# A change to a kernel

A Trainium2 kernel in Tile. Each change is traced through the code before it is run; then its result is given, and at the end why.

## The inputs

From the reference program:

~~~python
D_MODEL = 1024
BATCH = 1
SEQ = 256
DEPTH = 1
SB_WIDTH = D_MODEL // 2
SB_HEAD_DIM = 64
SB_HEADS = SB_WIDTH // SB_HEAD_DIM
SB_BLOCK = 128
HGRN_WIDTH = D_MODEL // 2
HGRN_HEAD_DIM = 128
HGRN_HEADS = HGRN_WIDTH // HGRN_HEAD_DIM
HGRN_CHUNK = 64
N_EXPERTS = 32
TOP_K = 4
D_FF = D_MODEL
SWIGLU_ALPHA = 1.702
SWIGLU_LIMIT = 7.0
EXPERT_BLOCK = 128
DEEPNORM_ALPHA = (2 * DEPTH) ** 0.25
DEEPNORM_BETA = (8 * DEPTH) ** -0.25
LN_EPS = 1e-5
RMS_EPS = 1e-6
IN_SPLITS = (SB_WIDTH, SB_WIDTH, SB_WIDTH, HGRN_WIDTH, HGRN_WIDTH, HGRN_WIDTH, HGRN_WIDTH, D_MODEL, D_MODEL)
IN_WIDTH = sum(IN_SPLITS)
GRID_W = 64
HEAD_DIM = 64
NA_HEADS = D_MODEL // 256
NA_WIDTH = NA_HEADS * HEAD_DIM
NA_KR_MAX = 8
NA_KC = 16
MLA_HEADS = D_MODEL // 128
MLA_NOPE = 64
MLA_ROPE = 32
MLA_V = 64
MLA_Q_RANK = 384
MLA_KV_RANK = 256
MLA_WIDTH = MLA_HEADS * MLA_V
ROPE_THETA = 10000.0
Q_BLOCK = 128
CONV_WIDTH = D_MODEL // 4
CONV_K = 3
D_MIX = NA_WIDTH + MLA_WIDTH + CONV_WIDTH
EPS = 1e-6
def setup_inputs(seed=0):
    out = dict(first_inputs(seed))
    for name, value in second_inputs(seed + 1).items():
        if name != "x":
            out[name + "_2"] = value
    return out
def setup_inputs(seed=0):
    import zlib
    import numpy as np
    out = dict(_drawn_inputs(seed))
    spreads = {}
    factors = {'hgrn_lb_logits': 8.0,
     'hgrn_norm_g': 6.514,
     'router_b': 6.779,
     'expert_b_up': 8.0,
     'expert_b_down': 8.0,
     'norm1_g_2': 3.602,
     'norm2_g_2': 3.8,
     'na_q_g_2': 8.0,
     'na_k_g_2': 8.0,
     'na_rpb_2': 8.0,
     'mla_q_a_g_2': 8.0,
     'mla_kv_a_g_2': 4.115,
     'mla_qn_g_2': 8.0,
     'mla_kn_g_2': 8.0,
     'mla_qr_g_2': 8.0,
     'mla_kr_g_2': 8.0,
     'conv_b_2': 64.0,
     'out_norm_g_2': 3.978}
    for name, (base, spread) in spreads.items():
        noise = np.random.default_rng([zlib.crc32(name.encode()), seed]).standard_normal(out[name].shape)
        drawn = base * np.exp(spread * noise) if base else spread * noise
        out[name] = __import__('jax').numpy.asarray(drawn.astype(out[name].dtype))
    for name, factor in factors.items():
        out[name] = (out[name] * factor).astype(out[name].dtype)
    return out
~~~

## The kernel

This version passes the check below. Parts that the changes do not touch are left out, as marked.

~~~python
import math
from contextlib import ExitStack, contextmanager
import numpy as np
import concourse.bass as bass
import concourse.tile as tile
from concourse import mybir
from concourse._compat import with_exitstack
F32 = mybir.dt.float32
F32R = mybir.dt.float32r
I32 = mybir.dt.int32
AF = mybir.ActivationFunctionType
OP = mybir.AluOpType
PSUM = bass.MemoryType.PSUM
P = 128
T = 256
D = 1024
# ... lines 17 to 21 left out
NE = 32
CAP = 64
def _const_blocks():
# ... lines 25 to 27 left out
    b["ident"] = (s == t)
# ... lines 29 to 33 left out
        same = (s >> l) == (t >> l)
# ... lines 35 to 48 left out
    out, at, off = [], {}, 0
    for k, v in b.items():
        v = np.asarray(v, np.float32)
        out.append(v)
        at[k] = (off, v.shape[1])
        off += v.shape[1]
# ... lines 55 to 85 left out
def rsqrt(nc, dst, ms, eps, t, scale=1.0):
    nc.vector.tensor_scalar(t, ms, scale, eps, op0=OP.mult, op1=OP.add)
    nc.scalar.activation(dst, t, AF.Ln)
    last = nc.scalar.activation(dst, dst, AF.Exp, scale=-0.5)
    nc.vector.tensor_tensor(t, t, dst, op=OP.mult)
    nc.vector.scalar_tensor_tensor(t, t, -0.5, dst, op0=OP.mult, op1=OP.mult)
    return last, nc.vector.scalar_tensor_tensor(dst, t, 1.5, dst, op0=OP.add, op1=OP.mult)
def split(nc, pool, src, tag, hi_eng="act", lo_eng="dve"):
    hi = pool.tile(list(src.shape), F32R, name=tag + "h")
    lo = pool.tile(list(src.shape), F32R, name=tag + "l")
    split_into(nc, hi, lo, src, hi_eng, lo_eng)
    return hi, lo
def split_into(nc, hi, lo, src, hi_eng="act", lo_eng="dve"):
    if hi_eng == "act":
        nc.scalar.activation(hi, src, AF.Copy)
    elif hi_eng == "dve":
        nc.vector.tensor_copy(hi, src)
    else:
        nc.gpsimd.tensor_copy(hi, src)
    e = nc.vector if lo_eng == "dve" else nc.gpsimd
    e.tensor_tensor(lo, src, hi, op=OP.subtract)
# ... lines 107 to 111 left out
def after(tc, *insts):
    with ExitStack() as ctx:
        for i in insts:
            ctx.enter_context(tc.issue_after(i.ins))
        yield
def setup(ctx, tc, A):
    nc = tc.nc
    E = Env()
    E.nc, E.tc = nc, tc
    E.w2, E.turn = None, 0
    E.w = ctx.enter_context(tc.tile_pool(name="w", bufs=NW))
    E.c = ctx.enter_context(tc.tile_pool(name="c", bufs=1))
    nc.scalar.preload_act_table_set("natural_log_exp_and_others")
    E.ident = E.c.tile([P, P], F32, name="ident")
    nc.sync.dma_start(E.ident, A["consts"][:, 0:P])
    E.cols = E.c.tile([P, NCOL], F32, name="cols")
    nc.sync.dma_start(E.cols, A["cols"])
    return E
def colv(E, name, i=0, n=1, r=slice(None)):
    o = COL[name][0] + i
    return E.cols[r, o:o + n]
def unit(E, src):
    nc = E.nc
    if E.w2 is not None:
        i = E.turn % (NW + NW2)
        E.turn += 1
        pool, name = (E.w2, "u2") if i < NW2 else (E.w, "u")
    else:
        pool, name = E.w, "u"
    u = pool.tile(list(src.shape), F32, name=name)
    nc.sync.dma_start(u, src)
    return u
class Weights:
    def __init__(self, E, pool, srcs):
        self.E, self.pool, self.srcs, self.at, self.done, self.units = E, pool, srcs, 0, [], []
    def load(self, n):
        while len(self.units) < min(n, len(self.srcs)):
            self.units.append(unit(self.E, self.srcs[len(self.units)].rearrange("(k p) c -> p k c", p=P)))
    def ahead(self, n, lo_eng="dve"):
        self.load(n)
        while len(self.done) < min(n, len(self.srcs)):
            u = self.units[len(self.done)]
            self.done.append(self.split(u, u.shape[1], (u.shape[1] + 1) // 2, lo_eng))
    def split(self, u, kk, n, lo_eng="dve"):
        parts = [split(self.E.nc, self.pool, u[:, i:min(i + n, kk)], "s", lo_eng=lo_eng) for i in range(0, kk, n)]
        return lambda k, c: tuple(t[:, k % n, c] for t in parts[k // n])
    def __call__(self, src):
        i = self.at
        assert str(src) == str(self.srcs[i])
        self.at += 1
        self.ahead(i + 2)
        return self.done[i]
def row_bcast(E, pool, src, n, name, **kw):
    t = pool.tile([P, n], F32, name=name, **kw)
    E.nc.sync.dma_start(t, bass.AP(tensor=src.tensor, offset=src.offset, ap=[[0, P], [1, n]]))
    return t
class LayerNorm:
# ... lines 169 to 177 stand in the diff
        rs = tm.tile([P, 2, 2], F32, name="lnrs", bufs=1)
        for a in range(2):
            nc.vector.bn_aggr(mv[:, a], self.st[:, a].rearrange("p a b -> p (a b)"))
# ... lines 181 to 189 stand in the diff
        al = ctx.enter_context(tc.tile_pool(name="al", bufs=1))
        sp2 = ctx.enter_context(tc.tile_pool(name="asp", bufs=4))
        tm = ctx.enter_context(tc.tile_pool(name="atm", bufs=2))
        pp = ctx.enter_context(tc.tile_pool(name="aps", bufs=2, space=PSUM))
        ectx = ctx.enter_context(ExitStack())
        ae = ectx.enter_context(tc.tile_pool(name="ae", bufs=1))
        win, sbw, hgw, wo = A["w_in"][0], A["w_branch_sb"][0], A["w_branch_hgrn"][0], A["w_out"][0]
        SQ, SK, SV, HQ, HF, HI, HG, GS, GH = 0, 512, 1024, 1536, 2048, 2560, 3072, 3584, 4608
        cols = lambda t, n, *at: [t[:, i:i + n] for i in at]
        order = cols(win, 256, *(i + j for i in (HF, HQ, HI, SK, SQ, SV, HG) for j in (0, 256)))
        order += cols(win, 256, *range(GS, GS + 1024, 256)) + cols(sbw, 512, 0, 512)
        for i in range(2):
            order += cols(win, 256, GH + 512 * i, GH + 512 * i + 256) + cols(hgw, 512, 512 * i)
        order += cols(wo, 256, *range(0, 1024, 256))
        wsplit = Weights(E, sp2, order)
        xsrc = A["x"][0].rearrange("(a p) d -> p a d", p=P)
        w0src = order[0].rearrange("(k p) c -> p k c", p=P)
        x = E.w.tile([P, 2, D], F32, name="u")
# ... lines 208 to 214 left out
        def turn_x(c):
            ps = pp.tile([P, 2, T], F32, name="one")
            for j in range(2):
                for a in range(2):
                    nc.tensor.transpose(ps[:, j, a * P:(a + 1) * P], x[:, a, (c + j) * P:(c + j + 1) * P], E.ident)
# ... lines 220 to 252 left out
        def sigm(e, ps):
            nc.scalar.activation(e, ps, AF.Exp, scale=-1.0)
            nc.vector.tensor_scalar(e, e, 2.0 ** 62, None, op0=OP.min)
            nc.scalar.activation(e, e, AF.Ln, bias=1.0)
            nc.scalar.activation(e, e, AF.Exp, scale=-1.0)
# ... lines 258 to 261 left out
        nc.vector.tensor_tensor(lg2, lg2, mx[:, None, :].to_broadcast([P, 2, 4]), op=OP.subtract)
# ... lines 263 to 268 left out
        ps = pp.tile([P, 4, P], F32, name="one")
        for h in range(4):
            nc.tensor.matmul(ps[:, h], mx[:, h:h + 1].to_broadcast([P, P]), E.ident, start=(h == 0), stop=(h == 3))
        pl = ps.rearrange("p h t -> p (h t)")
        nc.scalar.activation(lb, pl, AF.Copy)
# ... lines 274 to 298 left out
        def gate_f(i, ps):
            cs = slice(i * 256, (i + 1) * 256)
            e = tm.tile([P, 2, T], F32, name="sg")
            sigm(e, ps)
            bc = lambda r: r[:, None, cs].to_broadcast([P, 2, 256])
            nc.vector.tensor_tensor(e, e, bc(oml), op=OP.mult)
            nc.vector.tensor_tensor(f[:, :, cs], e, bc(lb), op=OP.add)
            g = tm.tile([P, 2, T], F32, name="g", bufs=1)
            nc.scalar.activation(g, f[:, :, cs], AF.Ln)
            split_into(nc, gh[:, :, cs], gl[:, :, cs], g)
            nc.vector.tensor_scalar(f[:, :, cs], f[:, :, cs], -1.0, 1.0, op0=OP.mult, op1=OP.add)
# ... lines 310 to 313 left out
        def turn_k():
            for h in range(0, 4, 2):
                ps = pp.tile([P, 2, T], F32, name="one")
                for j in range(2):
                    for a in range(2):
                        nc.tensor.transpose(ps[:, j, a * P:(a + 1) * P], f[:, a, (h + j) * P:(h + j + 1) * P], E.ident)
                nc.scalar.activation(kT[:, h:h + 2], ps, AF.Copy)
        def copy_n(dst, i, ps):
            nc.scalar.activation(dst[:, :, i * 256:(i + 1) * 256], ps, AF.Copy)
# ... lines 323 to 329 left out
                    ps = pp.tile([P, 4, P], F32, name="one")
# ... lines 331 to 341 left out
        def hg_s(h):
# ... lines 343 to 356 left out
            ps = pp.tile([P, 512], F32, name="one")
            nc.tensor.matmul(ps[:, :P], ex[:, 7, 0:P], ex[:, 7, P:T], start=True, stop=True)
            nc.scalar.activation(sc[:, 1], ps[:, :P], AF.Copy)
# ... lines 360 to 362 left out
            po = pp.tile([P, 512], F32, name="one")
# ... lines 364 to 369 left out
        def hg_n(h):
            pr = pp.tile([P, 512], F32, name="one")
            nc.tensor.matmul(pr[:, :T], meanm, RS[h], start=True, stop=True)
            rs = tm.tile([P, T], F32, name="rs", bufs=1)
            rsqrt(nc, rs, pr[:, :T], 1e-6, RS[h])
            nc.vector.scalar_tensor_tensor(ohT[:, h], ohT[:, h], colv(E, "hng", h), rs, op0=OP.mult, op1=OP.mult)
        Z, S, U = {}, {}, {}
        def st_z(hp):
# ... lines 378 to 386 left out
            nc.scalar.activation(u, u, AF.Exp, scale=-1.0)
            nc.scalar.activation(u, u, AF.Ln, bias=1.0)
# ... lines 389 to 393 left out
        def st_l(hp):
            z, s_ = Z[hp], S[hp]
            for hh in range(2):
                nc.tensor.matmul(z[:, hh, 0:384], K["negtri"], s_[:, hh], start=False, stop=False,
                                 skip_group_check=True)
                nc.tensor.matmul(z[:, hh, P:256], negones, s_[:, hh, 256:384], start=False, stop=True,
                                 skip_group_check=True)
# ... lines 401 to 406 left out
            po = pp.tile([P, 512], F32, name="one")
# ... lines 408 to 417 left out
        levf = unit(E, A["consts"][:, CAT["lev"][0]:])
# ... lines 419 to 428 left out
        nc.scalar.activation(skT[:, 0:2], proj_t(SK), AF.Copy)
# ... lines 430 to 432 left out
        nc.scalar.activation(skT[:, 2:4], proj_t(SK + 256), AF.Copy)
# ... lines 434 to 438 left out
        nc.scalar.activation(sqT[:, 0:2], proj_t(SQ), AF.Copy, scale=0.125)
# ... lines 440 to 442 left out
        nc.scalar.activation(sqT[:, 2:4], proj_t(SQ + 256), AF.Copy, scale=0.125)
# ... lines 444 to 474 left out
        h1 = open_h1()
        al2 = ctx.enter_context(tc.tile_pool(name="al2", bufs=1))
        def mod_step(n=1):
            for _ in range(n):
# ... lines 479 to 485 left out
        def branch(name, oh, ol, i):
            w = wsplit(name[:, i * 512:(i + 1) * 512])
            pss = [pp.tile([P, 2, T], F32, name="pj") for _ in range(2)]
            for j in range(4):
                for k in range(4):
                    mm3(nc, pss[j // 2][:, j % 2], w(k, slice(j * P, (j + 1) * P)), (oh[:, k], ol[:, k]),
                        k + j % 2 == 0, k + j % 2 == 4)
            return pss
        for i in range(2):
            for jj, ps in enumerate(branch(sbw, osh, osl, i)):
# ... lines 496 to 500 left out
        for i in range(2):
# ... lines 502 to 507 left out
            if i == 0:
                x = unit(E, xsrc)
                ln = LayerNorm(E, tm)
            for jj, ps in enumerate(branch(hgw, ogh, ogl, i)):
# ... lines 512 to 516 left out
        X = experts()
# ... lines 518 to 520 left out
        def h_turn(i):
            ps = pp.tile([P, 2, T], F32, name="one")
            for j in range(2):
                for a in range(2):
                    nc.tensor.transpose(ps[:, j, a * P:(a + 1) * P], h1[:, a, (2 * i + j) * P:(2 * i + j + 1) * P],
                                        E.ident)
            hTs[i] = tm.tile([P, 2, T], F32, name="hTr", tag="sg")
            nc.scalar.activation(hTs[i], ps, AF.Copy)
        def h_logit(i):
            for k in (2 * i, 2 * i + 1):
                r = slice(32 * (k % 4), 32 * (k % 4) + 32)
                nc.tensor.matmul(pl[r], X.grw[:, k], hTs[i][:, k % 2], start=(k < 4), stop=(k >= 4),
                                 tile_position=(0, r.start))
        for i in range(4):
            cs = slice(i * 256, (i + 1) * 256)
            w = wsplit(wo[:, cs])
            if i == 3:
                X.load_up(0)
                X.load_up(1, NW + NW2 - 8)
            ps = pp.tile([P, 2, T], F32, name="pj")
            for k in range(8):
                for a in range(2):
# ... lines 543 to 549 stand in the diff
                h_turn(i - 1)
        h_logit(2)
        h_turn(3)
        h_logit(3)
        lt = tm.tile([P, T], F32, name="lt", tag="sg")
        nc.scalar.activation(lt, pl, AF.Copy)
        ps = pp.tile([P, 2, NE], F32, name="pj")
        for a in range(2):
            nc.tensor.matmul(ps[:, a], lt[:, a * P:(a + 1) * P], X.fold, start=(a == 0), stop=(a == 1))
# ... lines 559 to 565 stand in the diff
    for c in range(0, 8, 2):
        ps = pp.tile([P, 2, T], F32, name=tag)
        for j in range(2):
            for a in range(2):
                nc.tensor.transpose(ps[:, j, a * P:(a + 1) * P], src[:, a, (c + j) * P:(c + j + 1) * P], E.ident)
        copy(dst, c, ps)
class Experts:
    def __init__(self, E, A, pool):
        nc = E.nc
        self.E, self.A, self.wup, self.wdn = E, A, A["expert_w_up"][0], A["expert_w_down"][0]
        self.up_u, self.dn_u = {}, {}
        self.rw = pool.tile([P, 8, NE], F32, name="rw")
        nc.sync.dma_start(self.rw, A["router_w"][0].rearrange("(k p) e -> p k e", p=P))
        self.rb = row_bcast(E, pool, A["router_b"], NE, "rb")
        self.lg = pool.tile([P, 2, NE], F32, name="lg")
        self.cr = pool.tile([P, 2, NE], F32, name="cr")
        self.grw = pool.tile([P, 8, NE], F32, name="grw")
        self.bup = pool.tile([NE, 2048], F32, name="bup")
        nc.sync.dma_start(self.bup, A["expert_b_up"][0])
        self.bdn = pool.tile([NE, D], F32, name="bdn")
# ... lines 586 to 593 left out
        self.scan = pool.tile([P, 2, NE], F32, name="scan")
        nc.gpsimd.memset(self.scan, 1.0)
        nc.gpsimd.memset(self.scan[:, :, 0:1], 0.0)
        self.fold = pool.tile([P, NE], F32, name="fold")
        nc.vector.tensor_reduce(self.fold, E.ident.rearrange("p (g e) -> p e g", g=4), op=OP.add,
                                axis=mybir.AxisListType.X)
    def fold_ln(self, pp, tag):
        nc, E = self.E.nc, self.E
        nc.vector.tensor_tensor(self.grw, self.rw, colv(E, "l1g", 0, 8)[:, :, None].to_broadcast([P, 8, NE]),
                                op=OP.mult)
        ps = pp.tile([P, 2, NE], F32, name=tag)
        for k in range(8):
            nc.tensor.matmul(ps[:, 0], self.ones, self.grw[:, k], start=(k == 0), stop=False)
        for k in range(8):
            nc.tensor.matmul(ps[:, 1], colv(E, "l1b", k).to_broadcast([P, P]), self.rw[:, k], start=False,
                             stop=(k == 7))
        nc.vector.tensor_copy(self.cr[:, 0], ps[:, 0])
        nc.vector.tensor_add(self.cr[:, 1], ps[:, 1], self.rb)
    def logits(self, z, ln):
        nc = self.E.nc
        for a in range(2):
            d = self.lg[:, a]
            nc.vector.scalar_tensor_tensor(d, self.cr[:, 0], ln.mu[:, a:a + 1], z[:, a], op0=OP.mult, op1=OP.subtract)
            nc.vector.scalar_tensor_tensor(d, d, ln.nrs[:, a:a + 1], self.cr[:, 1], op0=OP.mult, op1=OP.add)
    def load_up(self, e, n=8):
        u = self.up_u.setdefault(e, [])
        while len(u) < n:
# ... lines 621 to 628 stand in the diff
    m8 = rp.tile([P, 2, 8], F32, name="m8")
    for a in range(2):
        nc.vector.max(m8[:, a], lg[:, a])
    def bc(t):
        return t.to_broadcast([P, 2, NE])
    gt = rp.tile([P, 2, NE], F32, name="gt")
    eq = rp.tile([P, 2, NE], F32, name="eq")
    cur = rp.tile([P, 2, NE], F32, name="cur")
    cnt = rp.tile([P, 2, 1], F32, name="cnt")
    nc.vector.tensor_tensor(gt, lg, bc(m8[:, :, 3:4]), op=OP.is_gt)
    nc.vector.tensor_tensor(eq, lg, bc(m8[:, :, 3:4]), op=OP.is_equal)
    nc.vector.tensor_reduce(cnt, gt, op=OP.add, axis=mybir.AxisListType.X)
    flat = lambda t: t.rearrange("p a e -> p (a e)")
    nc.vector.tensor_tensor_scan(flat(cur), flat(X.scan), flat(eq), 0.0, op0=OP.mult, op1=OP.add)
    sel = rp.tile([P, 2, NE], F32, name="sel")
    nc.vector.tensor_tensor(cur, cur, bc(cnt), op=OP.add)
# ... lines 645 to 648 left out
    ps = pp.tile([P, 3, NE], F32, name="t")
# ... lines 650 to 654 left out
    nc.vector.tensor_tensor(gates, lg, bc(m8[:, :, 0:1]), op=OP.subtract)
    gexp = nc.scalar.activation(gates, gates, AF.Exp)
    with tc.issue_after(gexp.ins):
        nc.scalar.preload_act_table_set("sigmoid_and_others")
# ... lines 659 to 662 left out
    over = rp.tile([P, 2, NE], F32, name="over")
# ... lines 664 to 672 left out
def phase_b(E, A, X, acc):
    nc, tc = E.nc, E.tc
    up_u, dn_u, bup, it = X.up_u, X.dn_u, X.bup, X.it
    with ExitStack() as ctx:
        b1 = ctx.enter_context(tc.tile_pool(name="b1", bufs=1))
        pp = ctx.enter_context(tc.tile_pool(name="bps", bufs=1, space=PSUM))
        R = Env()
        R.hh = hh = b1.tile([P, 2, D], F32R, name="hh")
        R.hl = hl = b1.tile([P, 2, D], F32R, name="hl")
        R.gates = gates = b1.tile([P, 2, NE], F32, name="gates")
        R.pos = pos = b1.tile([P, 2, NE], F32, name="pos")
# ... lines 684 to 687 left out
        for a in range(2):
            for i in range(2):
                c = slice(i * 512, (i + 1) * 512)
                split_into(nc, hh[:, a, c], hl[:, a, c], acc[:, a, c], lo_eng=("dve", "pool")[i])
        def scale_acc():
            lng = row_bcast(E, rp, A["ln1_g"], D, "lng")
            lnb = row_bcast(E, rp, A["ln1_b"], D, "lnb")
            for t in (lng, lnb):
                nc.scalar.activation(t, t, AF.Copy, scale=ALPHA)
            for a in range(2):
                e = nc.vector if a == 0 else nc.gpsimd
                e.tensor_tensor(acc[:, a], acc[:, a], lng, op=OP.mult)
                e.tensor_tensor(acc[:, a], acc[:, a], lnb, op=OP.add)
        def late():
            with after(tc, *sw_last, last_dg[0]):
# ... lines 703 to 705 left out
        def b_down():
            gT = b1.tile([NE, T], F32, name="gT")
            ps = pp.tile([P, 2, P], F32, name="t")
            for a in range(2):
                nc.tensor.transpose(ps[:NE, a], gates[:, a], E.ident)
            nc.scalar.activation(gT, ps[:NE], AF.Copy)
            for a in range(2):
                for i in range(2):
# ... lines 714 to 717 left out
                    nc.vector.tensor_tensor(acc[:, a, c], acc[:, a, c], ps, op=OP.add)
        Dm, xgs, Gs, last_dg = {}, {}, {}, []
        def prep_x(g):
# ... lines 721 to 731 left out
            for c in range(0, 8, 2):
# ... lines 733 to 741 left out
                for j in range(2):
                    g_, b_ = colv(E, "l1g", c + j), colv(E, "l1b", c + j)
                    if j == 0:
                        nc.scalar.activation(xg[:, c + j], ps[:, j], AF.Identity, bias=b_, scale=g_)
# ... lines 746 to 749 left out
        def prep_g(g):
            dg = Dm[g]
            for e in range(2):
                ps = pp.tile([P, 2, T], F32, name="t")
                for ee in range(2):
                    for a in range(2):
                        nc.tensor.transpose(ps[:, ee, a * P:(a + 1) * P],
                                            dg[:, a, 2 * e + ee].rearrange("p i s -> p (i s)"), E.ident)
                G = tm.tile([P, 2, T], F32, name="G", bufs=4)
                nc.scalar.activation(G, ps, AF.Copy)
                Gs[4 * g + 2 * e], Gs[4 * g + 2 * e + 1] = G[:, 0], G[:, 1]
        acts = {}
        def up(e):
            xg = xgs[e // 4]
            sl = slice((e % 4) * CAP, (e % 4 + 1) * CAP)
            ps = pp.tile([P, 2, 512], F32, name="up", bufs=2)
            sel_e = E.ident[0:NE, e:e + 1].to_broadcast([NE, CAP])
            for b in range(2):
                for i in range(2):
                    c = slice(b * 1024 + i * 512, b * 1024 + (i + 1) * 512)
                    nc.tensor.matmul(ps[i * 64:(i + 1) * 64, b], sel_e, bup[:, c], start=True, stop=False)
            for k in range(8):
                for b in range(2):
                    for i in range(2):
                        c = slice(b * 1024 + i * 512, b * 1024 + (i + 1) * 512)
# ... lines 775 to 781 stand in the diff
                for j in range(2):
# ... lines 783 to 803 stand in the diff
        overflow(E, A, X, rp, pp, R, acc)
        octx.close()
        loaded = load_late(E, A, b1)
        tm = ctx.enter_context(tc.tile_pool(name="btm", bufs=2))
        acts[0] = swiglu(nc, tm, ps, [P, 2, 256])
        prep_g(0)
        b_down()
        for e in range(1, NE + 1):
            if e == 2:
                late()
            if e < NE:
                X.load_up(e)
                acts[e] = swiglu(nc, tm, up(e), [P, 2, 256])
                if e % 4 == 1 and e // 4 + 1 < 8:
# ... lines 818 to 824 stand in the diff
    s = tm.tile(shape, F32, name="sws" + n, bufs=1)
    l = tm.tile(shape, F32, name="swl" + n, bufs=1)
    act = tm.tile(shape, F32, name="act" + n)
    sl = (slice(None),) * (len(shape) - 1)
    nc.vector.tensor_scalar(g, ps[sl + (slice(0, None, 2),)], 7.0, None, op0=OP.min)
    sg = nc.scalar.activation(s, g, AF.Sigmoid, scale=1.702)
    nc.vector.tensor_scalar(l, ps[sl + (slice(1, None, 2),)], 7.0, -7.0, op0=OP.min, op1=OP.max)
    nc.vector.scalar_tensor_tensor(l, l, 1.0, g, op0=OP.add, op1=OP.mult)
    sw_last[:] = [sg, nc.vector.tensor_mul(act, l, s)]
    return act
def overflow(E, A, X, b1, pp, R, acc):
    nc, tc = E.nc, E.tc
    wup, wdn, bup = A["expert_w_up"][0], A["expert_w_down"][0], A["expert_b_up"][0]
    it = b1.tile([P, NE], F32, name="ite")
    nc.gpsimd.iota(it, pattern=[[1, NE]], base=0, channel_multiplier=0, allow_small_or_imprecise_dtypes=True)
    at = b1.tile([P, 1], F32, name="at")
    nc.gpsimd.memset(at, -1.0)
    over, ones = R.over, X.ones
    ups = pp.tile([P, 2, 512], F32, name="up", bufs=2)
    with ExitStack() as ctx:
        tm = ctx.enter_context(tc.tile_pool(name="otm", bufs=1))
        with tc.If(nc.values_load(R.flag[0:1, 0:1], min_val=0, max_val=1) > 0):
            idr = tm.tile([P, P], F32R, name="idr")
            nc.scalar.activation(idr, E.ident, AF.Copy)
            hT = tm.tile([P, 8, T], F32, name="hT")
            for k in range(8):
                ps = pp.tile([P, 2, T], F32, name="g")
                for a in range(2):
                    for n, part in enumerate((R.hh, R.hl)):
                        nc.tensor.matmul(ps[:, 0, a * P:(a + 1) * P], part[:, a, k * P:(k + 1) * P], idr,
                                         start=(a + n == 0), stop=(a + n == 2))
                nc.scalar.activation(hT[:, k], ps[:, 0], AF.Identity, bias=colv(E, "l1b", k), scale=colv(E, "l1g", k))
            with tc.For_i(0, NE, 1) as e:
                nc.vector.tensor_scalar(at, at, 1.0, None, op0=OP.add)
                for a in range(2):
                    w8 = tm.tile([P, NE], F32, name="w8")
# ... lines 861 to 864 left out
                    aT = tm.tile([P, 8, P], F32, name="oaT")
                    for b in range(2):
# ... lines 867 to 870 left out
                        for k in range(8):
                            u = tm.tile([P, D], F32, name="ou")
                            nc.sync.dma_start(u, wup[bass.ds(e, 1), k * P:(k + 1) * P, b * D:(b + 1) * D]
# ... lines 874 to 879 left out
                        for j in range(4):
                            nc.tensor.transpose(ps[:, j], act[:, j // 2, (j % 2) * P:(j % 2 + 1) * P], E.ident)
                        nc.scalar.activation(aT[:, 4 * b:4 * b + 4], ps, AF.Copy)
                    ys = [pp.tile([P, 512], F32, name=n) for n in ("y", "c")]
                    for c in range(8):
                        u = tm.tile([P, D], F32, name="ou")
                        nc.sync.dma_start(u, wdn[bass.ds(e, 1), c * P:(c + 1) * P, :].rearrange("o p c -> (o p) c"))
                        for j in range(2):
                            nc.tensor.matmul(ys[j], aT[:, c], u[:, j * 512:(j + 1) * 512], start=(c == 0), stop=(c == 7))
                    for j in range(2):
                        d = acc[:, a, j * 512:(j + 1) * 512]
                        nc.vector.scalar_tensor_tensor(d, ys[j], wt, d, op0=OP.mult, op1=OP.add)
def load_late(E, A, tmp):
    nc = E.nc
    o, w = CAT["grp"]
    E.grp = E.late.tile([P, w], F32, name="kgrp")
# ... lines 896 to 906 left out
    E.bias = E.late.tile([P, 2, 4, T], F32, name="nabias")
    z = A["rpbx"]
    for r in range(4):
        src = bass.AP(tensor=z.tensor, offset=z.offset + (3 - r) * 64, ap=[[28 * 64, 64], [7 * 64, 4], [1, T]])
        h = (r % 2) * 64
        nc.sync.dma_start(E.bias[h:h + 64, r // 2], src)
    return inv, gr, pos, ok
def prep_c(E, tmp, loaded):
# ... lines 915 to 922 left out
    E.cs = E.late.tile([P, 2, 2, 16], F32, name="cossin")
# ... lines 924 to 928 left out
    for i, quarter in ((0, 0.25), (1, 0.0)):
        d = E.cs[:, i]
# ... lines 931 to 939 left out
    E.ropeC = E.late.tile([P, 2, 2, 32], F32, name="ropeC")
    E.ropeS = E.late.tile([P, 2, 2, 32], F32, name="ropeS")
# ... lines 942 to 947 left out
def prep_sin(E):
    nc = E.nc
    last = nc.scalar.activation(E.cs, E.cs, AF.Sin)
    for i in range(2):
        for h in range(2):
            hs = slice(16 * h, 16 * h + 16)
            for t, k in ((E.ropeC, 0), (E.ropeS, 1)):
                nc.gpsimd.tensor_tensor(t[:, i, :, hs], t[:, i, :, hs], E.cs[:, k], op=OP.mult)
    return last
def prep_mod(E, A):
    nc = E.nc
    E.mod = E.c.tile([P, 48], F32, name="mod")
    E.cact = E.c.tile([P, 8], F32, name="cact")
    e = E.c.tile([P, 8], F32, name="cacte")
    cv = colv(E, "c", 0, 8)
    nc.scalar.activation(e, cv, AF.Exp, scale=-1.0)
    nc.vector.tensor_scalar(e, e, 2.0 ** 62, None, op0=OP.min)
    nc.scalar.activation(e, e, AF.Ln, bias=1.0)
    nc.scalar.activation(e, e, AF.Exp, scale=-1.0)
    nc.vector.tensor_mul(E.cact, cv, e)
    E.one = E.c.tile([P, 1], F32, name="one1")
    nc.vector.memset(E.one, 1.0)
def prep_bias(E, loaded):
    ok = loaded[3]
    for a in range(2):
        b = E.bias[:, a].rearrange("p h (j w) -> p (h j) w", j=4)
        for i, op in ((0, OP.mult), (1, OP.add)):
            E.nc.gpsimd.tensor_tensor(b, b, ok[:, None, i * 64:(i + 1) * 64].to_broadcast([P, 16, 64]), op=op)
class Modulation:
    def __init__(self, E, A, thirds, rows):
        self.E, self.w, self.rows = E, A["w_ada_2"][0], rows
        self.todo = [(j, k) for j in thirds for k in range(8)]
    def load(self):
# ... lines 981 to 983 left out
        return unit(self.E, self.w[k * P:(k + 1) * P, j * 2048:(j + 1) * 2048])
    def step_sum(self, pool, pp, tag):
        nc, E = self.E.nc, self.E
# ... lines 987 to 990 left out
        if k == 0:
            self.acc = pool.tile([P, 2048], F32, name="moda")
            nc.scalar.activation(self.acc, u, AF.Copy, scale=E.cact[:, 0:1])
        else:
            nc.scalar.activation(u, u, AF.Copy, scale=E.cact[:, k:k + 1])
            nc.gpsimd.tensor_tensor(self.acc, self.acc, u, op=OP.add)
        if k == 7:
            ps = pp.tile([P, 512], F32, name=tag)
            for i in range(4):
                nc.tensor.matmul(ps[32 * i:32 * i + 1], E.one, self.acc[:, i * 512:(i + 1) * 512], start=True,
# ... lines 1001 to 1003 left out
        nc, E = self.E.nc, self.E
# ... lines 1005 to 1015 left out
    def turn(self, src, pp, tag):
        nc, E, j = self.E.nc, self.E, self.j
        row = self.rows("modr")
        nc.gpsimd.memset(row, 0.0)
        for i in range(4):
            nc.scalar.activation(row[32 * i:32 * i + 1], src[32 * i:32 * i + 1], AF.Copy)
        ps = pp.tile([P, 4, P], F32, name=tag)
        for b in range(4):
            nc.tensor.transpose(ps[:, b], row[:, b * P:(b + 1) * P], E.ident)
# ... lines 1025 to 1027 left out
def phase_c(E, A, x1, out, tap):
    nc, tc = E.nc, E.tc
    with ExitStack() as ctx:
# ... lines 1031 to 1045 left out
        wsplit = Weights(E, sp2, order)
        ab = c1.tile([P, 2, 8], F32, name="ab")
        def scale_ab(i):
            nc.vector.scalar_tensor_tensor(ab[:, i], E.mod[:, 8 + 24 * i:16 + 24 * i], 1.0,
                                           colv(E, "n1g" if i == 0 else "n2g", 0, 8), op0=OP.add, op1=OP.mult)
        scale_ab(0)
        mod = E.mod
        with ExitStack() as ctx2:
            c2 = ctx2.enter_context(tc.tile_pool(name="c2", bufs=1))
            tm = ctx2.enter_context(tc.tile_pool(name="ctm", bufs=2))
            pp = ctx2.enter_context(tc.tile_pool(name="cps", bufs=1, space=PSUM))
            pj_ctx = ctx2.enter_context(ExitStack())
            pj = pj_ctx.enter_context(tc.tile_pool(name="cpj", bufs=3, space=PSUM))
            pm_ = pj_ctx.enter_context(tc.tile_pool(name="cpm", bufs=1, space=PSUM))
            M = Modulation(E, A, (1, 2), lambda n: tm.tile([P, 512], F32, name=n, tag="gsq", bufs=3))
            def mod_step(n=1):
                for _ in range(n):
# ... lines 1063 to 1075 stand in the diff
            pm = pp.tile([P, 512], F32, name="t")
            def mean_sq(c):
                nc.scalar.activation(sqs[:, c:c + 2], x1T[:, c:c + 2], AF.Square)
                for cc in (c, c + 1):
                    nc.tensor.matmul(pm[:, :T], m1024, sqs[:, cc], start=(cc == 0), stop=(cc == 7))
            for c in range(0, 8, 2):
                ps = pj.tile([P, 2, T], F32, name="pj")
                for j in range(2):
                    for a in range(2):
                        nc.tensor.transpose(ps[:, j, a * P:(a + 1) * P], x1[:, a, (c + j) * P:(c + j + 1) * P], E.ident)
                for j in range(2):
                    g, b = colv(E, "l2g", c + j), colv(E, "l2b", c + j)
                    if j == 0:
                        nc.scalar.activation(x1T[:, c + j], ps[:, j], AF.Identity, bias=b, scale=g)
                    else:
                        nc.vector.tensor_scalar(x1T[:, c + j], ps[:, j], g, b, op0=OP.mult, op1=OP.add)
# ... lines 1092 to 1098 left out
            def shift_split(c, h, sh):
                return (nc.scalar.activation(hTh[:, c], h, AF.Identity, bias=sh),
                        nc.vector.scalar_tensor_tensor(hTl[:, c], h, sh, hTh[:, c], op0=OP.add, op1=OP.subtract))
            for c in range(8):
# ... lines 1103 to 1105 left out
                if c == 4:
                    with after(tc, *done):
# ... lines 1108 to 1124 left out
            def head_t(src, dst, width, heads, g, n):
                for h in range(0, heads, 2):
                    ps = pj.tile([P, 2, T], F32, name="pj")
                    for j in range(2):
                        for a in range(2):
                            nc.tensor.transpose(ps[:width, j, a * P:(a + 1) * P],
                                                src[:, a, (h + j) * width:(h + j + 1) * width], E.ident)
                    nc.scalar.activation(dst[:n, h:h + 2], ps[:n], AF.Copy, scale=g)
            def bc(r, n):
                return r[:, :, :, None].to_broadcast([P, 2, r.shape[2], n])
# ... lines 1135 to 1147 left out
            X = mybir.AxisListType.X
            def qk_norm(col):
# ... lines 1150 to 1152 left out
                st = tm.tile([P, 3, 2, 4], F32, name="st4")
                nc.vector.tensor_reduce(st[:, 0], sq.rearrange("p a (h d) -> p a h d", d=64), op=OP.add, axis=X)
                rsqrt(nc, st[:, 1], st[:, 0], 1e-6, st[:, 2], 1.0 / 64)
                nc.vector.tensor_tensor(sq.rearrange("p a (h d) -> p a h d", d=64),
                                        ps.rearrange("p a (h d) -> p a h d", d=64), bc(st[:, 1], 64), op=OP.mult)
                return sq
            def c_raw(i):
                nc.scalar.activation(raw[:, :, i * 256:(i + 1) * 256], proj_n(768 + i * 256), AF.Copy)
            def rope(dst, x, heads, i):
# ... lines 1162 to 1167 left out
                nc.vector.tensor_tensor(dst, x, y, op=OP.add)
            def c_norm():
                ss = tm.tile([P, 3, 2, 3], F32, name="css", bufs=1)
                parts = ((0, 384), (384, 640), (640, 672))
                for i, (c0, c1_) in enumerate(parts):
                    for a in range(2):
                        sq = tm.tile([P, 2, T], F32, name="gsq", bufs=3)
                        n = c1_ - c0
                        nc.scalar.activation(sq.rearrange("p a b -> p (a b)")[:, :n], raw[:, a, c0:c1_], AF.Square,
                                             scale=n ** -0.5, accum_out=ss[:, 0, a, i:i + 1])
                rsqrt(nc, ss[:, 1], ss[:, 0], 1e-6, ss[:, 2])
                for i, (c0, c1_) in enumerate(parts):
# ... lines 1180 to 1185 left out
            def c_t(js):
                for j in js:
                    ps = pj.tile([P, 2, T], F32, name="pj")
                    for a in range(2):
                        nc.tensor.transpose(ps[:, 0, a * P:(a + 1) * P], raw[:, a, j * P:(j + 1) * P], E.ident)
                    g = colv(E, "qag", j) if j < 3 else colv(E, "kvag", j - 3)
                    nc.scalar.activation(ch[:, j], ps[:, 0], AF.Copy, scale=g)
                    nc.vector.scalar_tensor_tensor(cl[:, j], ps[:, 0], g, ch[:, j], op0=OP.mult, op1=OP.subtract)
            def ukv(w, a):
                ts = slice(a * P, (a + 1) * P)
                for i in range(2):
# ... lines 1197 to 1200 left out
                    nc.scalar.activation(vm[:, a, i * 256:(i + 1) * 256].rearrange("p (h d) -> p h d", d=64),
                                         ps[:, :, 64:], AF.Copy)
                    sq = tm.tile([P, 4, 64], F32, name="gsq", bufs=3)
                    nc.scalar.activation(sq, ps[:, :, :64], AF.Square)
                    st = tm.tile([P, 3, 4], F32, name="st5")
                    nc.vector.tensor_reduce(st[:, 0], sq, op=OP.add, axis=X)
                    rsqrt(nc, st[:, 1], st[:, 0], 1e-6, st[:, 2], 1.0 / 64)
                    nc.vector.tensor_tensor(kc[:, a, 4 * i:4 * i + 4, :64], ps[:, :, :64],
                                            st[:, 1, :, None].to_broadcast([P, 4, 64]), op=OP.mult)
            qr = tm.tile([P, 2, 8, 32], F32, name="qr", bufs=1)
            def uq(hh):
                w = wsplit(wuq[:, hh * 384:(hh + 1) * 384])
                h4 = slice(4 * hh, 4 * hh + 4)
                for a in range(2):
# ... lines 1215 to 1221 left out
                    st = tm.tile([P, 3, 2, 4], F32, name="st4")
                    nc.vector.tensor_reduce(st[:, 0, 0], sq[:, :, :64], op=OP.add, axis=X)
                    nc.vector.tensor_reduce(st[:, 0, 1], sq[:, :, 64:], op=OP.add, axis=X)
                    nc.vector.tensor_scalar(st[:, 0, 1], st[:, 0, 1], 2.0, None, op0=OP.mult)
                    rsqrt(nc, st[:, 1], st[:, 0], 1e-6, st[:, 2], 1.0 / 64)
                    nc.vector.tensor_tensor(qc[:, a, h4, :64], ps[:, :, :64],
                                            st[:, 1, 0, :, None].to_broadcast([P, 4, 64]), op=OP.mult)
                    nc.vector.tensor_tensor(qr[:, a, h4], ps[:, :, 64:],
                                            st[:, 1, 1, :, None].to_broadcast([P, 4, 32]), op=OP.mult)
# ... lines 1231 to 1233 left out
            def mix_norm(c, src):
                m = mix[:, c]
                sq = tm.tile([P, T], F32, name="msq")
                nc.scalar.activation(sq, src, AF.Square)
                def rest():
                    pm = pp.tile([P, 512], F32, name="t")
                    nc.tensor.matmul(pm[:, :T], E.grp, sq, start=True, stop=True)
                    rs = tm.tile([P, T], F32, name="mrs", bufs=1)
                    rsqrt(nc, rs, pm[:, :T], 1e-6, sq)
                    nc.vector.scalar_tensor_tensor(m, src, colv(E, "ong", c), rs, op0=OP.mult, op1=OP.mult)
# ... lines 1244 to 1248 left out
            def conv_a():
                nc.scalar.activation(cx, proj_t(1440), AF.Copy)
            def conv_b():
                nc.scalar.activation(cb, proj_t(1696), AF.Copy)
# ... lines 1253 to 1283 left out
            nc.scalar.activation(vna, proj_n(512), AF.Copy)
# ... lines 1285 to 1290 left out
            def score(i):
                ps = pp.tile([P, 2, T], F32, name="s", bufs=2)
                if i < 4:
# ... lines 1294 to 1297 left out
                    nc.vector.tensor_tensor(s, ps, E.bias[:, :, i], op=OP.add)
                    scale = 1.0
                else:
# ... lines 1301 to 1303 left out
                    s, scale = ps, 96.0 ** -0.5
                pr = tm.tile([P, 2, T], F32, name="pr")
                st = tm.tile([P, 2, 2], F32, name="ast")
                nc.vector.tensor_reduce(st[:, 0], s, op=OP.max, axis=X, negate=True)
                if scale != 1.0:
                    nc.vector.tensor_scalar(st[:, 0], st[:, 0], scale, None, op0=OP.mult)
                for a in range(2):
                    nc.scalar.activation(pr[:, a], s[:, a], AF.Exp, bias=st[:, 0, a:a + 1], scale=scale,
                                         accum_out=st[:, 1, a:a + 1])
                nc.vector.reciprocal(st[:, 1], st[:, 1])
                for a in range(2):
                    nc.vector.tensor_scalar(pr[:, a], pr[:, a], st[:, 1, a:a + 1], None, op0=OP.mult)
                PR[i] = pr
            def turn(i):
                pt = pp.tile([P, 2, T], F32, name="t")
                for b in range(2):
                    for a in range(2):
                        nc.tensor.transpose(pt[:, b, a * P:(a + 1) * P], PR[i][:, a, b * P:(b + 1) * P], E.ident)
                pT = tm.tile([P, 2, T], F32, name="pT")
                nc.scalar.activation(pT, pt, AF.Copy)
# ... lines 1324 to 1396 left out
        with ExitStack() as ctx2:
# ... lines 1398 to 1401 left out
            with tc.tile_pool(name="dps", bufs=2, space=PSUM) as pp:
# ... lines 1403 to 1416 left out
            with tc.tile_pool(name="eps", bufs=1, space=PSUM) as pp:
# ... lines 1418 to 1425 left out
                o = c3.tile([P, 2, D], F32, name="o")
# ... lines 1427 to 1429 left out
                for a in range(2):
                    for c in range(0, 8, 4):
                        ps = pp.tile([P, 4, P], F32, name="t", bufs=2)
                        for j in range(4):
                            nc.tensor.transpose(ps[:, j], x1T[:, c + j, a * P:(a + 1) * P], E.ident)
                        nc.scalar.activation(o[:, a, c * P:(c + 4) * P], ps.rearrange("p a b -> p (a b)"), AF.Copy)
# ... lines 1436 to 1440 left out
        "router_b", "expert_w_up", "expert_b_up", "expert_w_down", "expert_b_down", "ln2_g", "ln2_b", "positions_2",
        "w_ada_2", "w_in_2", "mla_w_uq_2", "mla_w_ukv_2", "w_out_2", "w_gu_2", "w_down_2"]
@with_exitstack
def kernel_body(ctx, tc, A, out):
    nc = tc.nc
    E = setup(ctx, tc, A)
    prep_mod(E, A)
    wctx = ExitStack()
    X = []
    def open_h1():
        acc = ctx.enter_context(tc.tile_pool(name="h1p", bufs=1, side="right")).tile([P, 2, D], F32, name="acc")
        X.append(wctx.enter_context(tc.tile_pool(name="bc", bufs=1, side="right")))
        E.w2 = wctx.enter_context(tc.tile_pool(name="w2", bufs=NW2, side="right"))
        return acc
    acc, X = phase_a(E, A, open_h1, lambda: Experts(E, A, X[0]))
    E.late = ctx.enter_context(tc.tile_pool(name="late", bufs=1))
# ... lines 1457 to 1464 stand in the diff
    from concourse.bass_utils import run_bass_kernel_spmd
    nc = bacc.Bacc("TRN2", target_bir_lowering=False, num_devices=1)
    given = {n: np.ascontiguousarray(inputs[n]) for n in _INS}
    given["cols"] = pack_cols(inputs)
    given["rpbx"] = spread_rpb(inputs["na_rpb_2"])
    given["ropeg"] = pack_rope(inputs)
    given["consts"] = CONSTS
    arrays, A = {}, {}
    for name, a in given.items():
        arrays[f"in_{name}_dram"] = a
        A[name] = nc.dram_tensor(f"in_{name}_dram", a.shape, mybir.dt.from_np(a.dtype), kind="ExternalInput").ap()
    out = nc.dram_tensor("out_0_dram", (1, T, D), F32, kind="ExternalOutput").ap()
    with tile.TileContext(nc) as tc:
        kernel_body(tc, A, out)
    r = run_bass_kernel_spmd(nc, [arrays], core_ids=[0])
    return r.results[0]["out_0_dram"]
~~~

## The check

Each version is built for the chip and then run in the instruction-level simulator with its race detector on. The run must end, and the outputs must be finite and agree with the reference within bounds. A version can fail by a data race, a semaphore race, a deadlock, NaN or inf, wrong values, a read of memory that it has not written, or a refusal by the build. The simulator fills memory that was never written with NaN and refuses most reads of bytes that still belong to an earlier tile. Tile gives a tile its slot at its first write; tiles of one tag take their slots in the order in which the code first writes them, while other ready work may be reordered; a deadlock over slots is found when the kernel is built.

## Change 1, to the kernel above

~~~diff
--- before.py
+++ after.py
@@ -169,9 +169,8 @@
     def __init__(self, E, tm):
         self.E, self.tm = E, tm
         self.st = tm.tile([P, 2, 4, 6], F32, name="lnst", bufs=1)
-    def chunk(self, h, i):
-        for a in range(2):
-            self.E.nc.vector.bn_stats(self.st[:, a, i], h[:, a, i * 256:(i + 1) * 256])
+    def chunk(self, h, a, i):
+        self.E.nc.vector.bn_stats(self.st[:, a, i], h)
     def scales(self):
         nc, tm = self.E.nc, self.tm
         mv = tm.tile([P, 2, 2], F32, name="lnmv", bufs=1)
@@ -181,9 +180,9 @@
         rsqrt(nc, rs[:, 0], mv[:, :, 1], 1e-5, rs[:, 1])
         self.mu, self.rs, self.nrs = mv[:, :, 0], rs[:, 0], rs[:, 1]
         nc.vector.tensor_scalar(self.nrs, self.rs, -1.0, None, op0=OP.mult)
-    def normal(self, h, a, c):
-        self.E.nc.vector.tensor_scalar(h[:, a, c], h[:, a, c], self.mu[:, a:a + 1], self.rs[:, a:a + 1],
-                                       op0=OP.subtract, op1=OP.mult)
+    def normal(self, dst, src, a):
+        self.E.nc.vector.tensor_scalar(dst, src, self.mu[:, a:a + 1], self.rs[:, a:a + 1], op0=OP.subtract,
+                                       op1=OP.mult)
 def phase_a(E, A, open_h1, experts):
     nc, tc = E.nc, E.tc
     with ExitStack() as ctx:
@@ -543,7 +542,8 @@
                     ts = slice(a * P, (a + 1) * P)
                     mm3(nc, ps[:, a], (meh[:, k, ts], mel[:, k, ts]), w(k, slice(0, 256)), k + a == 0, k + a == 8)
             nc.vector.scalar_tensor_tensor(h1[:, :, cs], x[:, :, cs], ALPHA, ps, op0=OP.mult, op1=OP.add)
-            ln.chunk(h1, i)
+            for a in range(2):
+                ln.chunk(h1[:, a, cs], a, i)
             if i > 1:
                 h_logit(i - 2)
             if i > 0:
@@ -559,7 +559,7 @@
         ln.scales()
         X.logits(ps, ln)
         for a in range(2):
-            ln.normal(h1, a, slice(0, D))
+            ln.normal(h1[:, a], h1[:, a], a)
         return h1, X
 def transpose_rows(E, pp, src, dst, tag, copy):
     nc = E.nc
@@ -621,8 +621,9 @@
             k = len(u)
             u.append(unit(self.E, self.wup[e, k * P:(k + 1) * P, :]))
     def load_dn(self, e):
-        self.dn_u[e] = [unit(self.E, self.wdn[e, c * 2 * P:(c + 1) * 2 * P, :].rearrange("(c p) d -> p c d", p=P))
-                        for c in range(4)]
+        w = self.wdn[e]
+        self.dn_u[e] = [unit(self.E, (w[c * 256:(c + 1) * 256, :] if e < NE - 1 else w[:, c * 256:(c + 1) * 256])
+                             .rearrange("(c p) d -> p c d", p=P)) for c in range(4)]
 def route(E, X, rp, pp, R):
     nc, tc = E.nc, E.tc
     lg = X.lg
@@ -775,7 +776,7 @@
                         nc.tensor.matmul(ps[i * 64:(i + 1) * 64, b], xg[:, k, sl], up_u[e][k][:, c],
                                          start=False, stop=(k == 7))
             return ps
-        def dn(e):
+        def turn_act(e):
             act = acts.pop(e)
             ps = pp.tile([P, 4, P], F32, name="t")
             for b in range(2):
@@ -783,21 +784,53 @@
                     nc.tensor.transpose(ps[:, 2 * b + j], act[:, b, j * P:(j + 1) * P], E.ident)
             aT = tm.tile([P, 4, P], F32, name="aT")
             nc.scalar.activation(aT, ps, AF.Copy)
+            return [aT[:, 2 * (c // 4) + c % 2, (c // 2) % 2 * 64:(c // 2) % 2 * 64 + 64] for c in range(8)]
+        def dn(e):
+            aT = turn_act(e)
             y = pp.tile([P, 512], F32, name="y")
             for c in range(8):
-                b, i, j = c // 4, (c // 2) % 2, c % 2
                 for oh in range(2):
-                    nc.tensor.matmul(y[oh * 64:(oh + 1) * 64], aT[:, 2 * b + j, i * 64:(i + 1) * 64],
+                    nc.tensor.matmul(y[oh * 64:(oh + 1) * 64], aT[c],
                                      dn_u[e][c // 2][:, c % 2, oh * 512:(oh + 1) * 512], start=(c == 0), stop=(c == 7))
             ys = tm.tile([P, 512], F32, name="ys")
             nc.scalar.activation(ys, y, AF.Copy)
             for a in range(2):
                 for oh in range(2):
                     r = slice(oh * 64, (oh + 1) * 64)
-                    pc = pp.tile([P, 512], F32, name="c" if e < NE - 1 else "cgty"[2 * a + oh])
+                    pc = pp.tile([P, 512], F32, name="c")
                     nc.tensor.matmul(pc, Gs[e][r, a * P:(a + 1) * P], ys[r], start=True, stop=True)
                     c = slice(oh * 512, (oh + 1) * 512)
                     nc.vector.tensor_tensor(acc[:, a, c], acc[:, a, c], pc, op=OP.add)
+        def dn_last():
+            e = NE - 1
+            aT = turn_act(e)
+            sums = [pp.tile([P, D], F32, name="up", bufs=2) for _ in range(2)]
+            for a in range(2):
+                for oh in range(2):
+                    c = slice(oh * 512, (oh + 1) * 512)
+                    nc.tensor.matmul(sums[a][:, c], E.ident, acc[:, a, c], start=True, stop=True)
+            ln = LayerNorm(E, tm)
+            for q in range(4):
+                y = pp.tile([P, P], F32, name="yc"[q % 2])
+                for c in range(8):
+                    for j in range(2):
+                        nc.tensor.matmul(y[j * 64:(j + 1) * 64], aT[c], dn_u[e][q][:, c, j * P:(j + 1) * P],
+                                         start=(c == 0), stop=(c == 7))
+                ys = tm.tile([P, P], F32, name="ysl")
+                nc.scalar.activation(ys, y, AF.Copy)
+                for a in range(2):
+                    for j in range(2):
+                        r, c = slice(j * 64, (j + 1) * 64), 2 * q + j
+                        nc.tensor.matmul(sums[a][:, c * P:(c + 1) * P], Gs[e][r, a * P:(a + 1) * P], ys[r], start=False,
+                                         stop=True, skip_group_check=True)
+                    ln.chunk(sums[a][:, q * 256:(q + 1) * 256], a, q)
+            ln.scales()
+            nm = tm.tile([P, 2], F32, name="lnnm", bufs=1)
+            nc.vector.tensor_tensor(nm, ln.mu, ln.nrs, op=OP.mult)
+            for i in range(2):
+                c = slice(i * 512, (i + 1) * 512)
+                nc.scalar.activation(acc[:, 0, c], sums[0][:, c], AF.Identity, bias=nm[:, 0:1], scale=ln.rs[:, 0:1])
+                ln.normal(acc[:, 1, c], sums[1][:, c], 1)
         prep_x(0)
         ps = up(0)
         scale_acc()
@@ -818,7 +851,11 @@
                     prep_x(e // 4 + 1)
                     prep_g(e // 4 + 1)
             X.load_dn(e - 1)
-            dn(e - 1)
+            if e < NE:
+                dn(e - 1)
+        with after(tc, *sw_last):
+            nc.scalar.preload_act_table_set("natural_log_exp_and_others")
+        dn_last()
 sw_last = []
 def swiglu(nc, tm, ps, shape, n=""):
     g = tm.tile(shape, F32, name="swg" + n, bufs=1)
@@ -1063,13 +1100,6 @@
                     M.step_mm(pm_, pp, "t")
             wsplit.load(1)
             mod_step(2)
-            ln = LayerNorm(E, tm)
-            for i in range(4):
-                ln.chunk(x1, i)
-            ln.scales()
-            for i in range(2):
-                for a in range(2):
-                    ln.normal(x1, a, slice(i * 512, (i + 1) * 512))
             m1024 = c2.tile([P, P], F32, name="m1024")
             nc.gpsimd.memset(m1024, 1.0 / D)
             sqs = c2.tile([P, 8, T], F32, name="sqs", tag="q3")
@@ -1457,8 +1487,6 @@
     phase_b(E, A, X, acc)
     wctx.close()
     E.w2 = None
-    with tc.issue_after(sw_last[0].ins):
-        nc.scalar.preload_act_table_set("natural_log_exp_and_others")
     phase_c(E, A, acc, out, None)
 def kernel(**inputs):
     import concourse.bacc as bacc
~~~

### Trace

1. Hunks in order.
- `chunk` takes a ready slice and `a, i`. One `bn_stats` into `st[:, a, i]`.
- `normal` takes `dst, src, a`.
- The two phase_a callers are adapted: `h1[:, a, cs]`, `h1[:, a]`.
- `load_dn`: expert 31 loads column blocks, shape [128, 8, 256], in place of row blocks [128, 2, 1024].
- `dn` is split. `turn_act` returns eight `aT` slices.
- `pc` always uses tag "c". New `dn_last`: two `sums` tiles (PSUM tag "up", bufs 2), `y` on tags "y"/"c", SBUF `ysl`, `lnnm`, `lnst`, `lnmv`, `lnrs` in `btm`. It writes `acc`.
- The loop skips `dn(31)`. The table preload moves before `dn_last`.
- The LayerNorm block leaves phase_c.
- The preload leaves `tile_two_blocks_kernel`.

2. Phase_a callers. `h1[:, a, cs]` with `cs = i*256..(i+1)*256` equals the old slice, and `normal(h1[:, a], h1[:, a], a)` equals the old full-width call. The instructions are identical.

3. `turn_act` index. The old code had b = c//4, i = (c//2)%2, j = c%2, slice `aT[:, 2b+j, i*64:...]`. New: c=0 gives [0, 0:64], c=3 gives [1, 64:128], c=7 gives [3, 64:128]. These match the old formula.

4. `load_dn(31)`. `w[:, q*256:(q+1)*256]` is [1024, 256], and `(c p) d -> p c d` gives [128, 8, 256], 8 KiB per partition, the size of the other units. `dn_u[e][q][:, c, jP:(j+1)P]` holds rows c*128.. and columns q*256+j*128.., the row chunk c that `aT[c]` paired with before. `load_dn(e - 1)` still runs at e=32, so the four units are loaded before `dn_last` reads them.

5. PSUM slots. `sums` is [128, 1024] fp32, 4 KiB, two banks, the size of the `[P, 2, 512]` "up" tile. No new tag appears, so the bank count is unchanged. Can the two slots be held for ever? `up(30)` and `up(31)` tiles are released once their `swiglu` reads finish, and these do not wait on `sums`. `ups` in `overflow` is used inside the `If`, ahead of the loop. Tags "y" and "c" (bufs 1): q=0 follows `dn(30)`'s `y`, q=1 follows its last `pc`, q=2 follows the `ys` copy of q=0, q=3 that of q=1. Each release depends only on earlier instructions, so the slots form no cycle.

6. Seeds. `matmul(sums[a][:, c], E.ident, acc[:, a, c], start=True, stop=True)` writes 512 columns, one whole bank, on 128 partitions. Per the Trainium skill, "PSUM — Partial Sum Buffer", the first flag clears the bank's bits, a write sets them on its columns, and the last flag has no effect on them. Four seeds land in four different banks, so none clears another's bits. The later `start=False` scatters therefore add onto `acc`. `acc` is read after `dn(30)`'s adds and `b_down` through tile dependencies. Both operands are F32 in SBUF.

7. `y` groups. `y[0:64]` and `y[64:128]` each start at c=0 in quadrants 0-1 and 2-3 of one bank. The zero region covers only the quadrants written, so the second start leaves the first group's bits alone. Both read 128 partitions, so these are column tiles. `ys[j*64+s, d]` is slot s at output column q*256+j*128+d. The destination index `c = 2q+j` gives columns (2q+j)*128, which is the same range: q=0 covers 0..255, q=3 covers 768..1023.

8. The scatter matmuls. For fixed a and q, j=0 uses `Gs[e][0:64, ...]` and `ys[0:64]`, j=1 uses partitions 64:128. The Trainium skill, "TensorE: Matmul & The Clock Gate", says the row position comes from where the operands start in SBUF, and that small-K matmuls in distinct row groups run concurrently. So j=0 is row tile 0 and j=1 is row tile 64, each with K=64.
Banks, 512 fp32 each:
- q=0: columns 0:128 and 128:256, both in the first bank of `sums[a]`.
- q=1: 256:384 and 384:512, first bank.
- q=2 and q=3: 512..1023, both pairs in the second bank.
Both outputs span all 128 partitions (M=128), so they share all four quadrants.

9. Does anything stand between j=0 and j=1? They are adjacent on TensorE. Both read the one `ys`, already waited for by j=0, and `Gs[31]` was written long before. `ln.chunk` comes after the `j` loop. The columns are disjoint, so no data dependency links them. Tile gives two TensorE instructions in one bank queue order only and leaves row-tile separation to the author, by a PSUM tile per row tile. The PSUM page cited in step 6 states that different row tiles may not access one bank at once, that software must synchronise them, and that such a pair was measured to raise the collision error at four or more fp32 columns. Each write here has 128. In-order start and end do not prevent overlap. The old code gave each `(a, oh)` its own `pc`: a single slot "c" with a VectorE add between uses, or four distinct banks "cgty" for the last expert. That separation is gone. The pair at q=0, a=0 is an unordered same-bank write from two row tiles.

10. VectorE against TensorE. `bn_stats` reads `sums[a][:, 0:256]` in the bank that q=1's scatters then write. Tile serialises same-bank pairs of two engines within one tile, which closes it. On the hardware a synchronised read in mid-group is legal. All eight `st[:, a, q]` are written before `bn_aggr`.

11. Final normalisation. `nm = mu * nrs = -mu*rs`, so `rs*x + nm = (x - mu)*rs`. `bias` and `scale` are [128, 1] SBUF pointers. ScalarE reads `sums[0]`, VectorE reads `sums[1]`: separate tiles, separate banks. `normal` has one PSUM tensor input. The writes to `acc` follow the seed reads through the data chain. Phase_c still applies `l2g`/`l2b` after its transposes, and the removed block held no waits beyond tile dependencies on `x1`. Other users of `ln` in phase_c are not among the printed lines.

12. Table preload. It follows the last `Sigmoid` on ScalarE, ahead of `rsqrt`'s `Ln` and `Exp`. The lines that call `prep_sin` are left out. SBUF growth in `btm` is about 1 KiB for `ysl` plus a few hundred bytes; the total cannot be formed.

13. Weighing. Indices, seeds, slots and normalisation close. The fault of step 9 is structural, met first at q=0, a=0, and repeated in all eight pairs. `skip_group_check=True` addresses the reopened accumulation group and adds no ordering. The Trainium skill does not say whether the pair is caught at build or at run. A small risk of SBUF refusal remains. The forecast is a PSUM bank conflict between the two row-tile scatters.

Verdict before the run: it fails with a data race (chance of passing: 22 in 100).

### Result

The version failed with a data race.

~~~text
PsumBankConflict: PSUM bank conflict (core 0): PE WRITE(up_7218) and the earlier PE WRITE(up_7218) both use PSUM bank 4, partitions 0-31, and nothing orders them: the earlier instruction is PE instruction #3933 and engine PE is only synchronized with PE instructions through #3929. PSUM collision: two Tensor Engine matmuls from different row tiles (stationary operands at SBUF partitions 0 and 64, tiling mode 64x128) write the same PSUM bank quadrant (partitions 0-127 and 0-127) without ordering. The PE array runs different row tiles of one tiling mode concurrently; on trn2 this is NRT error 1004 (PSUM_COLLISION) at 4 or more fp32 columns per matmul and silently wrong sums at 1-2 columns.
Prior Instruction I-7244 :  PE Matmult wait:S[Activation_49]>=374 out=[dt.float32@up_7218_set:[[1024, 128], [1, 128]]] in=[dt.float32@ysl_7242_set:[[128, 64], [1, 128]], dt.float32@G_6506_set+256:[[512, 64], [1, 128]]] start_tensor_calc=False stop_tensor_calc=True tile_size=(64, 128) tile_position=(0, 0) 
Current Instruction I-7245 :  PE Matmult out=[dt.float32@up_7218_set+128:[[1024, 128], [1, 128]]] in=[dt.float32@ysl_7242_set+8192:[[128, 64], [1, 128]], dt.float32@G_6506_set+33024:[[512, 64], [1, 128]]] start_tensor_calc=False stop_tensor_calc=True tile_size=(64, 128) tile_position=(64, 0)  update:S[PE_49]+=5
~~~

## Trying a fix

Step 9 found it: I-7244 and I-7245 are the q=0, a=0 scatters from stationary partitions 0 and 64, both writing `up_7218` in bank 4; PE is synchronized only through #3929. One full-height scatter per token half removes the second row tile.

~~~diff
--- before.py
+++ after.py
@@ -812,17 +812,15 @@
             ln = LayerNorm(E, tm)
             for q in range(4):
-                y = pp.tile([P, P], F32, name="yc"[q % 2])
+                cs = slice(q * 256, (q + 1) * 256)
+                y = pp.tile([P, 256], F32, name="yc"[q % 2])
                 for c in range(8):
-                    for j in range(2):
-                        nc.tensor.matmul(y[j * 64:(j + 1) * 64], aT[c], dn_u[e][q][:, c, j * P:(j + 1) * P],
-                                         start=(c == 0), stop=(c == 7))
-                ys = tm.tile([P, P], F32, name="ysl")
+                    j = c % 2
+                    nc.tensor.matmul(y[j * 64:(j + 1) * 64], aT[c], dn_u[e][q][:, c], start=(c < 2), stop=(c > 5))
+                ys = tm.tile([P, 256], F32, name="ysl")
                 nc.scalar.activation(ys, y, AF.Copy)
                 for a in range(2):
-                    for j in range(2):
-                        r, c = slice(j * 64, (j + 1) * 64), 2 * q + j
-                        nc.tensor.matmul(sums[a][:, c * P:(c + 1) * P], Gs[e][r, a * P:(a + 1) * P], ys[r], start=False,
-                                         stop=True, skip_group_check=True)
-                    ln.chunk(sums[a][:, q * 256:(q + 1) * 256], a, q)
+                    nc.tensor.matmul(sums[a][:, cs], Gs[e][:, a * P:(a + 1) * P], ys, start=False, stop=True,
+                                     skip_group_check=True)
+                    ln.chunk(sums[a][:, cs], a, q)
             ln.scales()
             nm = tm.tile([P, 2], F32, name="lnnm", bufs=1)
~~~

Even and odd `c` fill the two halves of `y`; `dn` applies each half of `Gs[e]` to the same slots, so both halves hold one scatter matrix and a 128-row matmul adds the partial sums. Every write into `sums` then uses the whole array height. `y` still fits a bank, and the two `ysl` buffers grow by 1 KiB in all. SBUF room, or a later fault in the moved normalisation, is the remaining risk; passing is likely. Chance of passing: 83 in 100.

The patched version passed the check.

The pass confirms that one 128-row scatter per `(a, q)` removes the collision, and that the moved normalisation then agrees with the reference; the patched version was not run on a chip. The patch cures the fault, since every write into `sums` now starts at row 0 and takes all 128 rows. It gives up the two concurrent row tiles and regroups the sum over `c`. No other printed place needs the same mending.

## Why change 1 failed

The rule is in the message and in the Trainium skill, "PSUM — Partial Sum Buffer", which agree: different row tiles may not write one bank quadrant at once, and software must order them. The page measured error 1004 at four or more fp32 columns; each write has 128, so a run on the chip is exposed to that error too. Before the change, a `pc` of its own for each scatter protected these matmuls.

The trace in hindsight. Steps 8 and 9 decided it, and both hold.

Step 5's claim that no new PSUM tag appears can be read off the printed lines, where "up", "y" and "c" all stood before the change; its remark that `ups` is used inside the `If` rested on left-out lines. Step 11 (other users of `ln`) and step 12 (`prep_sin`, the SBUF total) flagged their own gaps. The failing version was itself built and ran as far as the race detector, which settles its space doubt; the patched version, with a larger `ysl`, was built too. Its pass shows no second fault behind the first.

To carry over. When matmuls whose operands start at different SBUF partitions (row tiles 0 and 64) are redirected into one shared PSUM tile, compute the bank of each output from its column offset and its quadrants from its partitions. Disjoint columns inside one 512-column bank still collide where the outputs share a quadrant and the two matmuls are in one tiling mode, unless something more than queue order separates the pair.
